# A change to a kernel

A Trainium2 kernel in raw Bass. Each change is traced through the code before it is run; then its result is given, and at the end why.

## The inputs

From the reference program:

~~~python
D_MODEL = 1024
BATCH = 1
SEQ = 1024
DEPTH = 1
DEC_BATCH = 8
DEC_SEQ = 1
PAST_LEN = 1024
PAGE_SIZE = 128
DA_HEADS = 4
DA_QK_DIM = 64
DA_V_DIM = 2 * DA_QK_DIM
FX_HEADS = 8
FX_DIM = 64
DA_Q_COLS = DA_HEADS * 2 * DA_QK_DIM
DA_K_COLS = DA_HEADS * 2 * DA_QK_DIM
DA_V_COLS = DA_HEADS * DA_V_DIM
FX_COLS = FX_HEADS * FX_DIM
D_IN = DA_Q_COLS + DA_K_COLS + DA_V_COLS + 3 * FX_COLS + FX_HEADS
MIX_WIDTH = DA_HEADS * DA_V_DIM + FX_HEADS * FX_DIM
D_FF = 2816
CONV_W = 3
ROPE_THETA = 10000.0
Q_BLOCK = 128
NORM_EPS = 1e-6
kernel_name = "hymba_diff_fox_convffn_step"
_drawn_inputs = setup_inputs
def setup_inputs(seed: int = 0) -> dict:
    key = jax.random.key(seed)
    ks = iter(jax.random.split(key, 40))
    f32 = jnp.float32
    nrm = lambda shape, s=1.0: jax.random.normal(next(ks), shape, f32) * s
    n_pages = PAST_LEN // PAGE_SIZE
    n_pool = (DEC_BATCH * n_pages * 5) // 4
    perm = jax.random.permutation(next(ks), n_pool)[:DEC_BATCH * n_pages]
    page_table = perm.reshape(DEC_BATCH, n_pages).astype(jnp.int32)
    return {
        "x_prompt": nrm((BATCH, SEQ, D_MODEL)),
        "x_sample": nrm((DEC_BATCH, DEC_SEQ, D_MODEL)),
        "cache_diff_k": nrm((DEPTH, n_pool, PAGE_SIZE, DA_HEADS, 2 * DA_QK_DIM)),
        "cache_diff_v": nrm((DEPTH, n_pool, PAGE_SIZE, DA_HEADS, DA_V_DIM)),
        "cache_fox_k": nrm((DEPTH, n_pool, PAGE_SIZE, FX_HEADS, FX_DIM)),
        "cache_fox_v": nrm((DEPTH, n_pool, PAGE_SIZE, FX_HEADS, FX_DIM)),
        "cache_fox_logf": jax.nn.log_sigmoid(3.0 + nrm((DEPTH, n_pool, PAGE_SIZE, FX_HEADS))),
        "state_ffn_conv": nrm((DEPTH, DEC_BATCH, CONV_W - 1, D_FF)),
        "page_table": page_table,
        "attn_pre_g": 1.0 + nrm((DEPTH, D_MODEL), 0.02),
        "w_in": nrm((DEPTH, D_MODEL, D_IN), D_MODEL ** -0.5),
        "b_f": 3.0 + nrm((DEPTH, FX_HEADS), 0.1),
        "lam_q1": nrm((DEPTH, DA_QK_DIM), 0.1),
        "lam_k1": nrm((DEPTH, DA_QK_DIM), 0.1),
        "lam_q2": nrm((DEPTH, DA_QK_DIM), 0.1),
        "lam_k2": nrm((DEPTH, DA_QK_DIM), 0.1),
        "subln_g": 1.0 + nrm((DEPTH, DA_V_DIM), 0.02),
        "w_o": nrm((DEPTH, MIX_WIDTH, D_MODEL), MIX_WIDTH ** -0.5),
        "attn_post_g": 1.0 + nrm((DEPTH, D_MODEL), 0.02),
        "ffn_pre_g": 1.0 + nrm((DEPTH, D_MODEL), 0.02),
        "w_gate": nrm((DEPTH, D_MODEL, D_FF), D_MODEL ** -0.5),
        "w_up": nrm((DEPTH, D_MODEL, D_FF), D_MODEL ** -0.5),
        "conv_w": nrm((DEPTH, CONV_W, D_FF), CONV_W ** -0.5),
        "conv_b": nrm((DEPTH, D_FF), 0.02),
        "w_down": nrm((DEPTH, D_FF, D_MODEL), D_FF ** -0.5),
        "ffn_post_g": 1.0 + nrm((DEPTH, D_MODEL), 0.02),
    }
def setup_inputs(seed=0):
    import zlib
    import numpy as np
    out = dict(_drawn_inputs(seed))
    spreads = {}
    factors = {'lam_q2': 8.0,
     'subln_g': 3.59,
     'attn_post_g': 3.51,
     'ffn_pre_g': 2.781,
     'conv_b': 5.025,
     'ffn_post_g': 16.997,
     'cache_fox_logf': 2.99}
    for name, (base, spread) in spreads.items():
        noise = np.random.default_rng([zlib.crc32(name.encode()), seed]).standard_normal(out[name].shape)
        drawn = base * np.exp(spread * noise) if base else spread * noise
        out[name] = __import__('jax').numpy.asarray(drawn.astype(out[name].dtype))
    for name, factor in factors.items():
        out[name] = (out[name] * factor).astype(out[name].dtype)
    return out
~~~

## The kernel

This version passes the check below. Parts that the changes do not touch are left out, as marked.

~~~python
import math
from contextlib import ExitStack
import numpy as np
import concourse.bass as bass
# ... lines 5 to 10 stand in the diff
AX = mybir.AxisListType.X
P = 128
D = 1024
KC = D // P
SEQ = 1024
NT = SEQ // P
DB = 8
TOK = SEQ + DB
THIRD = TOK // 3
# ... lines 20 to 23 left out
HD = 64
GRP = MAPS * HD
# ... lines 26 to 29 left out
SCALE = HD ** -0.5
NEG = -1e37
THETA = 10000.0
LO_ROW = 32
QA, KA, QF, KF, VA, VF = range(6)
# ... lines 35 to 40 left out
def shape_constants():
# ... lines 42 to 49 left out
    diff = i < HD
    c[:, C_HM:C_HM + GRP] = np.where(diff[:, None], (col[None, :] // P) == (m[:, None] // 2),
                                     (col[None, :] // HD) == m[:, None])
    c[:, C_SIGN] = ~diff | (m % 2 == 0)
    c[:, C_SIGN + 1] = diff & (m % 2 == 1)
    c[:, C_SELB:C_SELB + DB] = (i[:, None] % HD // MAPS) == np.arange(DB)[None, :]
    half = HD // 2
    inv = np.float32(THETA) ** (-np.arange(half, dtype=np.float32) / np.float32(half))
    for t in range(NT + 1):
        pos = (t * P + i if t < NT else np.full(P, PAST)).astype(np.float32)
        ang = (pos[:, None] * inv[None, :]).astype(np.float32).astype(np.float64)
        at = C_ROPE + t * P
        c[:, at:at + half] = c[:, at + half:at + HD] = np.cos(ang)
        c[:, at + HD:at + HD + half] = -np.sin(ang)
        c[:, at + HD + half:at + 2 * HD] = np.sin(ang)
    for h in range(MAPS):
        c[h, C_SELH + h * P:C_SELH + (h + 1) * P] = 1.0
        c[LO_ROW + h, C_SELH + h * P:C_SELH + (h + 1) * P] = 1.0
    return c
class Place:
# ... lines 70 to 76 stand in the diff
        return self.made[key]
    def _make(self, off, name, cols, dt):
        self.n += 1
        return self.nc.alloc_sbuf_tensor_at(f"{name}_{self.n}", [P, cols], dt, offset=self.base + off)
def view(tensor, **dims):
    names = list(dims)
    return tensor[:, :].rearrange("p (%s) -> p %s" % (" ".join(names), " ".join(names)),
# ... lines 84 to 96 stand in the diff
    ht_hi = view(place.at(R_HI, "ht_hi", KC * TOK, F32R), k=KC, t=TOK)
    ht_lo = view(place.at(R_LO, "ht_lo", KC * TOK, F32R), k=KC, t=TOK)
    ht_hi_f = ht_hi.bitcast(F32)
    ident = place.at(R_ID, "ident", P)
    o = R_FREE
    w_hi = view(place.at(o, "w_hi", 2 * KC * GRP, F32R), s=2, k=KC, n=GRP); o += 8 * KC * GRP
    w_lo = view(place.at(o, "w_lo", 2 * KC * GRP, F32R), s=2, k=KC, n=GRP); o += 8 * KC * GRP
    RAW = 3
    raw = view(place.at(o, "w_raw", RAW * 2 * GRP), s=RAW, k=2, n=GRP); o += 4 * RAW * 2 * GRP
# ... lines 106 to 110 left out
    assert o == R_ZS
# ... lines 112 to 117 left out
    assert o == R_SCORES
    scores = place.at(o, "scores", DB * PAGES * 16); o += 4 * DB * PAGES * 16
    qbc = view(place.at(o, "q_bc", 2 * 2 * GRP), s=2, n=2 * GRP); o += 16 * GRP
    small = place.at(R_SMALL, "small", 64)
# ... lines 122 to 128 left out
    sem = lambda n: io["ctx"].enter_context(nc.semaphore("a_" + n))
    consts_in, ssq_done, ms_done, rstd_done = map(sem, ["consts_in", "ssq_done", "ms_done", "rstd_done"])
    x_in = [sem("x_in0"), sem("x_in1")]
    xn_done, tr_done, hi_done, lo_done = map(sem, ["xn_done", "tr_done", "hi_done", "lo_done"])
    raw_in = [sem(f"raw_in{s}") for s in range(RAW)]
    w_hi_done, w_lo_done, proj_done, evac, rope_step = map(sem, ["w_hi_done", "w_lo_done", "proj_done", "evac", "rope_step"])
    z_done, z_copy = map(sem, ["z_done", "z_copy"])
    stored = [sem("stored0"), sem("stored1")]
    zs_stored, qs_stored = map(sem, ["zs_stored", "qs_stored"])
    qbc_in = [sem("qbc_in0"), sem("qbc_in1")]
    kp_in = [sem(f"kp_in{s}") for s in range(KP)]
    mult_done, red_done, zeroed = map(sem, ["mult_done", "red_done", "zeroed"])
    lf_in = sem("lf_in")
    lf = view(place.at(R_LF, "lf_pages", DB * PAGES * MAPS), g=DB * PAGES, h=MAPS)
    f_in, wf_done, f_done, f_step, f_stored = map(sem, ["f_in", "wf_done", "f_done", "f_step", "f_stored"])
    PS = io["PS"]
# ... lines 145 to 161 left out
    with nc.Block() as block:
        @block.sync
        def _(sp):
            sp.dma_start(ident[:, :], io["consts"][:, C_ID:C_ID + P]).then_inc(consts_in, 16)
# ... lines 166 to 170 left out
            def load_x(t):
# ... lines 172 to 174 left out
                src = io["x"][t * P:t * P + P, :] if t < NT else io["xs"]
                sp.dma_start(x_sb[0:n, t % 2, :], src).then_inc(x_in[t % 2], 16)
# ... lines 177 to 218 left out
        def _(pool):
# ... lines 220 to 222 left out
            for t in range(NS):
                n = P if t < NT else DB
                pool.wait_ge(ssq_done, t + 1)
                pool.tensor_scalar(ms[0:n, t:t + 1], ssq[0:n, t:t + 1], 1.0 / D, EPS, ALU.mult, ALU.add).then_inc(ms_done, 1)
# ... lines 227 to 232 left out
            for g in range(DB * PAGES):
# ... lines 234 to 237 left out
                pool.tensor_tensor(kpage[:, g % KP, :], kpage[:, g % KP, :], qbc[:, b % 2, :], ALU.mult).then_inc(mult_done, 1)
        @block.scalar
        def _(act):
            def square(t):
# ... lines 242 to 245 left out
                act.activation(junk[0:n, :], x_sb[0:n, t % 2, :], ACT.Square, accum_out=ssq[0:n, t:t + 1]).then_inc(ssq_done, 1)
            def hi_part(t):
                n = P if t < NT else DB
                for half in range(2):
                    act.wait_ge(tr_done, 2 * t + half + 1)
                    src = PS[:, 4 + 2 * (t % 2) + half, 0:4 * n].rearrange("p (k n) -> p k n", n=n)
                    dst = (ht_hi[:, 4 * half:4 * half + 4, t * P:t * P + n] if t < NT else
# ... lines 253 to 274 left out
            for j, (i, t) in enumerate(steps):
# ... lines 276 to 291 left out
                if t < NT:
                    def pending(i=i, t=t, j=j, slot=slot, blk=blk):
# ... lines 294 to 297 left out
                        dst = (io["q_dram"][t * P:(t + 1) * P, (blk == QF) * GRP:(blk == QF) * GRP + GRP]
# ... lines 299 to 320 left out
        def _(dve):
# ... lines 322 to 325 left out
            def lo_part(t):
                n = P if t < NT else DB
                for half in range(2):
                    dve.wait_ge(hi_done, 2 * t + half + 1)
                    src = PS[:, 4 + 2 * (t % 2) + half, 0:4 * n].rearrange("p (k n) -> p k n", n=n)
                    sl = slice(4 * half, 4 * half + 4)
                    if t < NT:
                        hi, dst = ht_hi_f[:, sl, t * P:t * P + n], ht_lo[:, sl, t * P:t * P + n]
                    else:
                        hi, dst = hsp[:, sl, 0:n].bitcast(F32), hsp[:, sl, LO_ROW:LO_ROW + n]
# ... lines 336 to 348 left out
            def w_split(q):
                i, pair = divmod(q, 4)
                dve.wait_ge(w_hi_done, q + 1)
                sl = (slice(None), i % 2, slice(2 * pair, 2 * pair + 2), slice(None))
# ... lines 353 to 357 left out
            for j, (i, t) in enumerate(steps):
# ... lines 359 to 362 left out
                if uses_zraw(i, t):
# ... lines 364 to 366 left out
                    src = zraw[0:n, j % 2, :]
                    if t == NT:
                        ins = dve.tensor_tensor(zs[0:DB, blk, :], PS[0:DB, j % 4, :], src, ALU.add)
                        if is_rope(i, t):
# ... lines 371 to 373 left out
                            src = zs[0:DB, blk, :]
                        else:
                            ins.then_inc(z_done, 1)
                    if is_rope(i, t):
# ... lines 378 to 387 left out
                        if t < NT:
# ... lines 389 to 391 left out
                            dst = zst[:, slot, :]
                        else:
                            dst = src
# ... lines 395 to 417 left out
        def _(pe):
# ... lines 419 to 453 left out
def decode(nc, io, place):
    ident = place.at(R_ID, "ident", P)
# ... lines 456 to 479 left out
    cols = place.at(o, "cols", 16); o += 64
# ... lines 481 to 483 left out
    PS = io["PS"]
# ... lines 485 to 487 left out
    sem = lambda n: io["ctx"].enter_context(nc.semaphore("d_" + n))
    consts_in, zeroed, v_step, fb_done, mt_done, nm_done, e_done, lc_done = map(
        sem, ["consts_in", "zeroed", "v_step", "fb_done", "mt_done", "nm_done", "e_done", "lc_done"])
    pads_ready, padded, sel_done, lam_step = map(sem, ["pads_ready", "padded", "sel_done", "lam_step"])
    vp_in = [sem(f"vp_in{s}") for s in range(VP)]
    v_used = sem("v_used")
    diag8 = ident[0:DB, 0:DB].rearrange("p (k b m) -> p k b m", k=1, m=1).to_broadcast([DB, 2, DB, MAPS])
    with nc.Block() as block:
        @block.sync
        def _(sp):
            sp.dma_start(consts[:, :], io["consts"][:, C_SUFFIX:C_ROPE]).then_inc(consts_in, 16)
            for n, name in enumerate(("lam_q1", "lam_k1", "lam_q2", "lam_k2")):
                sp.dma_start(lamv[:, n, :], io[name].to_broadcast([P, HD])).then_inc(consts_in, 16)
# ... lines 501 to 508 left out
        def _(pool):
            pool.memset(epad[:, :, :, :], 0.0).then_inc(zeroed, 1)
        @block.scalar
        def _(act):
            act.wait_ge(lam_step, 3)
            act.activation(lsum, lsum, ACT.Exp).then_inc(lam_step, 1)
            act.wait_ge(v_step, io["D_SUB"])
            act.activation(scores[:, :], scores[:, :], ACT.Exp).then_inc(e_done, 1)
            act.wait_ge(v_step, io["D_PN"])
            act.activation(npad[0:DB, :], npad[0:DB, :], ACT.Exp).then_inc(e_done, 1)
            act.wait_ge(zeroed, 1)
            act.wait_ge(e_done, 2)
            for b in range(DB):
                act.activation(epad[:, 1, b * PAGES:(b + 1) * PAGES, b * MAPS:(b + 1) * MAPS], sc5[:, 1, b, :, :], ACT.Copy).then_inc(padded, 1)
        @block.vector
        def _(dve):
            count = [0]
            def step(ins):
                ins.then_inc(v_step, 1)
                count[0] += 1
                dve.wait_ge(v_step, count[0])
# ... lines 530 to 543 left out
            for n in range(2):
                dve.tensor_tensor(lamv[:, 4 + n, :], lamv[:, 2 * n, :], lamv[:, 2 * n + 1, :], ALU.mult).then_inc(lam_step, 1)
            dve.wait_ge(lam_step, 2)
            dve.tensor_reduce(lsum, lamv[:, 4:6, :], AX, ALU.add).then_inc(lam_step, 1)
# ... lines 548 to 581 left out
            step(dve.tensor_scalar(coef, sgn[:, 1:2], small[:, 50:51], sgn[:, 0:1], ALU.mult, ALU.add))
            step(dve.tensor_tensor(coef, coef, l_r, ALU.mult))
            dve.wait_ge(v_used, DB * PAGES)
            step(dve.scalar_tensor_tensor(gated[:, :], DOUT, coef, hm, ALU.mult, ALU.mult))
            assert count[0] == io["D_GATED"]
            dve.wait_ge(sel_done, 1)
            step(dve.tensor_copy(osamp[0:DB, 0:GRP], OD[0:DB, :]))
            step(dve.tensor_copy(osamp[0:DB, GRP:], OF[0:DB, :]))
        @block.tensor
        def _(pe):
# ... lines 592 to 594 left out
            pe.matmul(fb3, suffix, lf[:, :, :], start=True, stop=False, skip_group_check=True)
            for d in range(1, PAGES):
                n = (PAGES - d) * MAPS
                pe.matmul(fb3[:, :, 0:n], ones, lf[:, :, d * MAPS:], start=False, stop=False, skip_group_check=True)
            pe.matmul(FB.rearrange("p (b n m) -> p b n m", b=DB, m=MAPS), ones[0:DB, :],
                      lfpad[0:DB, :].rearrange("p (b n m) -> p b n m", b=DB, n=1).to_broadcast([DB, DB, PAGES, MAPS]),
                      start=False, stop=True, skip_group_check=True).then_inc(fb_done, 1)
            pe.wait_ge(v_step, io["D_M1"])
            pe.transpose(MT[:, 0:P], m1[:, :], ident[:, :]).then_inc(mt_done, 1)
# ... lines 604 to 610 left out
            for k, g in enumerate((VA, VF)):
                pe.matmul(DOUT[k * HD:(k + 1) * HD, :], npad[0:DB, k * HD:(k + 1) * HD], zs[0:DB, g, :], start=True, stop=False,
                          skip_group_check=True)
            for g in range(DB * PAGES):
                pe.wait_ge(vp_in[g % VP], 32 * (g // VP + 1))
                for k in range(2):
                    ins = pe.matmul(DOUT[k * HD:(k + 1) * HD, :], epad[:, k, g, :], vpage[:, g % VP, k * GRP:(k + 1) * GRP],
                                    start=False, stop=(g == DB * PAGES - 1), skip_group_check=True)
                ins.then_inc(v_used, 1)
            pe.wait_ge(v_step, io["D_GATED"])
            for k, dst in ((0, OD), (1, OF)):
                ins = pe.matmul(dst[0:DB, :], selb[k * HD:(k + 1) * HD, :], gated[k * HD:(k + 1) * HD, :], start=True, stop=True)
            ins.then_inc(sel_done, 1)
def attend(nc, io, place):
    ident = place.at(R_ID, "ident", P)
    small = place.at(R_SMALL, "small", 64)
    neg_lam = small[:, 50:51]
    f_sb = place.at(R_F, "f_tmp", 3 * (NT + 1) * MAPS)
    o = 0
    ks = view(place.at(o, "k_split", 4 * SEQ, F32R), s=2, m=2, n=SEQ); o += 16 * SEQ
    qh = view(place.at(o, "q_hi", 4 * SEQ, F32R), s=2, m=2, n=SEQ); o += 16 * SEQ
    ql = view(place.at(o, "q_lo", 4 * SEQ, F32R), s=2, m=2, n=SEQ); o += 16 * SEQ
    vh = view(place.at(o, "v_hi", 2 * NT * P, F32R), s=2, t=NT, n=P); o += 8 * NT * P
    vl = view(place.at(o, "v_lo", 2 * NT * P, F32R), s=2, t=NT, n=P); o += 8 * NT * P
    assert o <= R_ID
    o = R_FREE
    o_all = view(place.at(o, "o_all", NT * D), t=NT, n=D); o += 4 * NT * D
    qd = view(place.at(o, "q_twice", 2 * 2 * NT * P), s=2, m=2, t=NT, n=P); o += 16 * NT * P
    kd = view(place.at(o, "k_twice", 2 * 2 * NT * P), s=2, m=2, t=NT, n=P); o += 16 * NT * P
# ... lines 640 to 652 stand in the diff
    lft, csum, ones = probs[0:MAPS, 0, :], probs[0:MAPS, 1, :], probs[0:MAPS, 2, :]
    PS = io["PS"]
    sem = lambda n: io["ctx"].enter_context(nc.semaphore("b_" + n))
# ... lines 656 to 665 stand in the diff
    for _, _, maps in jobs:
        maps_before.append(maps_before[-1] + len(maps))
    blocks_of = lambda t: [(c, min(4, t + 1 - c)) for c in range(0, t + 1, 4)]
    def prep_at(J):
        u = jobs[J][0]
        n = J - first_job[u]
        if u + 1 == UNITS or (u >= 4 and n % 2):
            return None
        return n if u < 4 else n // 2
    t_end, p_end, nb = [0] * NJ, [8] + [0] * (UNITS - 1), 8
    for J in range(NJ + 1):
        if J < NJ and prep_at(J) is not None:
            nb += 1
            p_end[jobs[J][0] + 1] = nb
        if J >= 1:
            nb += len(blocks_of(jobs[J - 1][1]))
            t_end[J - 1] = nb
# ... lines 683 to 688 left out
    with nc.Block() as block:
        @block.sync
        def _(sp):
            sp.dma_start(craw, io["consts"][:, C_ID:C_ID + 2 * P]).then_inc(consts_in, 16)
            sp.dma_start(selraw, io["consts"][:, C_SELH:C_SELH + MAPS * P]).then_inc(consts_in, 16)
            for u in range(UNITS):
                if u >= 2:
                    sp.wait_ge(t_done, p_end[u - 2])
                    sp.wait_ge(v_ready, u - 1)
                q, qc, k, v, kc = sources(u)
                for m in range(2):
                    for twice in range(2):
                        for dst, src, c in ((kd, k, kc), (qd, q, qc)):
                            sp.dma_start(dst[:, u % 2, m, :, twice * HD:(twice + 1) * HD],
                                         src[:, c + m * HD:c + (m + 1) * HD].rearrange("(t p) c -> p t c", p=P)).then_inc(load_in[u % 2], 16)
                sp.dma_start(vr[:, u % 2, :, :], v[:, kc:kc + P].rearrange("(t p) c -> p t c", p=P)).then_inc(load_in[u % 2], 16)
        @block.gpsimd
# ... lines 706 to 712 stand in the diff
            kind, m, half = prep_batch(n)
            return (ks, qh)[kind][:, u % 2, m, half * 512:(half + 1) * 512]
        @block.scalar
        def _(act):
            b = 0
            act.wait_ge(consts_in, 32)
            act.activation(cid[:, :], craw[:, 0:P], ACT.Copy).then_inc(consts_done, 1)
            act.activation(cmask[:, :], craw[:, P:2 * P], ACT.Copy).then_inc(consts_done, 1)
            act.activation(selh[:, :, :], selraw.rearrange("p (h n) -> p h n", n=P), ACT.Copy).then_inc(consts_done, 1)
            def prep_hi(n, u):
                nonlocal b
# ... lines 724 to 746 stand in the diff
                        M = maps_before[J] + (m if u < 4 else 0)
                        n = (t + 1) * P
# ... lines 749 to 775 stand in the diff
            steps = [0, 0, 0]
            def step(n, s, ins):
                ins.then_inc(s, 1)
                steps[n] += 1
                dve.wait_ge(s, steps[n])
            dve.wait_ge(lft_done, 1)
            step(0, cb_step, dve.tensor_copy(lft, PS[0:MAPS, 0:2, :].rearrange("p b c -> p (b c)")))
            dve.wait_ge(ones_done, 2)
            step(0, cb_step, dve.tensor_tensor_scan(csum, ones, lft, 0.0, ALU.mult, ALU.add))
            step(0, cb_step, dve.tensor_scalar(csum, csum, -1.0 / SCALE, None, ALU.mult))
            step(0, cb_step, dve.tensor_copy(cb[0:MAPS, :], csum))
            step(0, cb_step, dve.tensor_tensor(cb[LO_ROW:LO_ROW + MAPS, :], csum, cb[0:MAPS, :].bitcast(F32), ALU.subtract))
            def prep_lo(n, u):
# ... lines 789 to 795 stand in the diff
                else:
                    dve.tensor_tensor(ql[:, u % 2, m, cols], src, qh[:, u % 2, m, cols].bitcast(F32), ALU.subtract).then_inc(t_lo, 1)
# ... lines 798 to 821 stand in the diff
                    for m in maps:
                        M = maps_before[J] + (m if u < 4 else 0)
                        k = m if u < 4 else 0
# ... lines 825 to 843 stand in the diff
            for t in range(NT):
                ins = pe.transpose(PS[0:MAPS, t // 4, t % 4 * P:t % 4 * P + P], f_sb[:, t * MAPS:(t + 1) * MAPS], ident[:, :])
# ... lines 846 to 854 stand in the diff
                if n == 0:
                    pe.wait_ge(load_in[u % 2], 16 * 9 * (u // 2 + 1))
                dst = bank()
                for c in range(4):
                    ins = pe.transpose(dst[:, c * P:(c + 1) * P], (kd, qd)[kind][:, u % 2, m, 4 * half + c, :], ident[:, :])
                ins.then_inc(t_done, 1)
                b += 1
            def qk(J):
                u, t, maps = jobs[J]
                s = u % 2
                if J == first_job[u]:
                    pe.wait_ge(t_lo, p_end[u])
                for m in maps:
                    M = maps_before[J] + (m if u < 4 else 0)
                    if M >= 2:
                        pe.wait_ge(exp_done, M - 1)
                    elif M == 0:
                        pe.wait_ge(cb_step, 5)
# ... lines 873 to 891 stand in the diff
                    for k in range(nblk):
# ... lines 893 to 915 stand in the diff
                    if n is not None:
# ... lines 917 to 924 stand in the diff
    ht_lo = view(place.at(R_LO, "ht_lo", KC * TOK, F32R), k=KC, t=TOK)
    osamp = place.at(R_OS, "o_sample", 2 * GRP)
    o = R_FREE
    o_all = view(place.at(o, "o_all", NT * D), t=NT, n=D); o += 4 * NT * D
    w_hi = view(place.at(o, "wo_hi", KC * D, F32R), k=KC, n=D); o += 4 * KC * D
    w_lo = view(place.at(o, "wo_lo", KC * D, F32R), k=KC, n=D); o += 4 * KC * D
    hsp = view(place.at(o, "o_sample_t", KC * P, F32R), k=KC, m=P)
    raw = view(place.at(o, "wo_raw", 2 * 512), s=2, n=512); o += 4 * KC * P
# ... lines 933 to 940 left out
    st = view(place.at(o, "stat", 32 * 4), k=4, c=32); o += 512
    assert o <= 212800, o
    PS = io["PS"]
    sem = lambda n: io["ctx"].enter_context(nc.semaphore("c_" + n))
    consts_in, consts_done, zeroed, w_hi_done, w_lo_done = map(sem, ["consts_in", "consts_done", "zeroed", "w_hi_done", "w_lo_done"])
    raw_in, x_in = [[sem(f"{n}{s}") for s in range(2)] for n in ("raw_in", "x_in")]
    a_step, a_sum, a_rstd, a_norm = map(sem, ["a_step", "a_sum", "a_rstd", "a_norm"])
    pool_step, t_done, t_hi, t_lo, b_done = map(sem, ["pool_step", "t_done", "t_hi", "t_lo", "b_done"])
    y_copy, y_low, y_ready, y_sq, y_rstd, c_step, x2_done, x2_stored, x2_sq, x2_rstd, h_done = map(
        sem, ["y_copy", "y_low", "y_ready", "y_sq", "y_rstd", "c_step", "x2_done", "x2_stored", "x2_sq", "x2_rstd", "h_done"])
    NS = NT + 1
    rows = lambda t: P if t < NT else DB
    attn = lambda t: o_all[:, t, :] if t < NT else osamp[0:DB, :]
# ... lines 954 to 964 left out
    with nc.Block() as block:
        @block.sync
        def _(sp):
# ... lines 968 to 974 left out
            for t in range(NS + 1):
                if t < NS:
                    if t >= 2:
                        sp.wait_ge(x2_done, t - 1)
                    src = io["x"][t * P:(t + 1) * P, :] if t < NT else io["xs"]
                    sp.dma_start(xr[0:rows(t), t % 2, :], src).then_inc(x_in[t % 2], 16)
                if t >= 1:
                    u = t - 1
                    sp.wait_ge(x2_done, u + 1)
                    sp.dma_start(io["x2_dram"][u * P:u * P + rows(u), :], x2[0:rows(u), :]).then_inc(x2_stored, 16)
            sp.wait_ge(x2_stored, 16 * NS)
        @block.gpsimd
        def _(pool):
            n_step = 0
            def rstd(k, t, c, width, done):
# ... lines 990 to 992 left out
                pool.tensor_scalar(st[0:n, 1, cs], st[0:n, 0, cs], 1.0 / width, EPS, ALU.mult, ALU.add).then_inc(pool_step, 1)
                n_step += 1
                pool.wait_ge(pool_step, n_step)
                pool.tensor_tensor(st[0:n, 2, cs], st[0:n, 1, cs], st[0:n, 3, cs], ALU.pow).then_inc(done, 1)
            pool.memset(st[:, 3, :], -0.5).then_inc(zeroed, 1)
# ... lines 998 to 1010 left out
        def _(act):
            b = 0
            def hi(t, dst_of):
                nonlocal b
                n = rows(t)
                for half in range(2):
                    act.wait_ge(t_done, b + 1)
                    src = PS[:, 4 + b % 4, 0:4 * n].rearrange("p (k n) -> p k n", n=n)
                    act.activation(dst_of(half), src, ACT.Copy).then_inc(t_hi, 1)
                    b += 1
            for q in range(NW):
                act.wait_ge(raw_in[q % 2], 16 * (q // 2 + 1))
                act.activation(w_hi[:, q // 2, q % 2 * 512:q % 2 * 512 + 512], raw[:, q % 2, :], ACT.Copy).then_inc(w_hi_done, 1)
            for t in range(-1, NS + 1):
                u = t - 1
                if u >= 0:
# ... lines 1027 to 1031 left out
                    act.activation(yb[0:n, u % 2, :].rearrange("p (b c) -> p b c", b=2), psum[0:n], ACT.Copy).then_inc(y_copy, 1)
                    if u == NT:
                        act.activation(yb[0:n, 1 - u % 2, :].rearrange("p (b c) -> p b c", b=2), psum[LO_ROW:LO_ROW + DB], ACT.Copy).then_inc(y_low, 1)
# ... lines 1035 to 1040 left out
                    act.activation(x2[0:n, :], yb[0:n, u % 2, :], ACT.Square, accum_out=st[0:n, 0, 8 + u % 2:9 + u % 2]).then_inc(y_sq, 1)
# ... lines 1042 to 1047 left out
                if u >= 0:
                    act.wait_ge(x2_done, u + 1)
                    if u:
                        act.wait_ge(t_done, h_batch[u - 1] + 2)
                    act.activation(h[0:n, :], x2[0:n, :], ACT.Square, accum_out=st[0:n, 0, 10 + u % 2:11 + u % 2]).then_inc(x2_sq, 1)
                    hi(u, lambda half: ht_hi[:, 4 * half:4 * half + 4, u * P:u * P + n])
        @block.vector
        def _(dve):
            b = 0
            n_a, n_c = 0, 0
            def lo(t, hi_of, dst_of):
                nonlocal b
                n = rows(t)
                for half in range(2):
                    dve.wait_ge(t_hi, b + 1)
                    src = PS[:, 4 + b % 4, 0:4 * n].rearrange("p (k n) -> p k n", n=n)
                    dve.tensor_tensor(dst_of(half), src, hi_of(half).bitcast(F32), ALU.subtract).then_inc(t_lo, 1)
                    b += 1
            dve.wait_ge(consts_in, 48)
            dve.tensor_scalar(g_sub[:, :], g_sub[:, :], 1.0 - LAM_INIT, None, ALU.mult).then_inc(consts_done, 1)
            for q in range(NW):
                dve.wait_ge(w_hi_done, q + 1)
                sl = (slice(None), q // 2, slice(q % 2 * 512, q % 2 * 512 + 512))
                dve.tensor_tensor(w_lo[sl], raw[:, q % 2, :], w_hi[sl].bitcast(F32), ALU.subtract).then_inc(w_lo_done, 1)
            dve.wait_ge(consts_done, 1)
            for t in range(-1, NS + 1):
                u, v = t - 1, t + 1
                if v < NS:
                    n = rows(v)
                    src = attn(v)[:, 0:GRP]
# ... lines 1078 to 1094 left out
                if v < NS:
# ... lines 1096 to 1101 left out
                    if v < NT:
                        cols = slice(v * P, (v + 1) * P)
# ... lines 1104 to 1112 left out
        def _(pe):
# ... lines 1114 to 1146 left out
def ffn(nc, io, place):
    ident = place.at(R_ID, "ident", P)
# ... lines 1149 to 1153 left out
    a_hi = view(place.at(o, "act_hi", 4 * TOK, F32R), s=4, t=TOK); o += 16 * TOK
    a_lo = view(place.at(o, "act_lo", 4 * TOK, F32R), s=4, t=TOK); o += 16 * TOK
# ... lines 1156 to 1168 left out
    stat = view(place.at(o, "stat", 4 * 16), k=4, c=16); o += 256
# ... lines 1170 to 1172 left out
    bias = cst[:, :, 2 * DB + 3]
# ... lines 1174 to 1181 left out
    PS = io["PS"]
    sem = lambda n: io["ctx"].enter_context(nc.semaphore("e_" + n))
# ... lines 1184 to 1190 left out
    t_done, y_copy, y_sq, y_step, y_rstd, n_done, out_done = map(
        sem, ["t_done", "y_copy", "y_sq", "y_step", "y_rstd", "n_done", "out_done"])
# ... lines 1193 to 1195 left out
    rows = lambda t: P if t < NT else DB
# ... lines 1197 to 1201 left out
    with nc.Block() as block:
        @block.sync
        def _(sp):
# ... lines 1205 to 1227 left out
            for t in range(NS + 1):
# ... lines 1229 to 1232 left out
                if t >= 1:
                    u = t - 1
                    sp.wait_ge(out_done, u + 1)
                    dst = io["y"][u * P:(u + 1) * P, :] if u < NT else io["ys"]
# ... lines 1237 to 1245 left out
        def _(pool):
# ... lines 1247 to 1254 left out
            for f in range(FC + 2):
# ... lines 1256 to 1258 left out
                for q in down_halves(f):
                    pool.wait_ge(wdh, q + 1)
                    sl = (slice(None), q // 2 % 2, slice(q % 2 * 512, q % 2 * 512 + 512))
# ... lines 1262 to 1274 left out
        def _(act):
# ... lines 1276 to 1326 left out
        def _(dve):
            def sums(g):
                for n in range(PER):
# ... lines 1330 to 1334 left out
                    dst, src = acc[:, d, i * THIRD:(i + 1) * THIRD], PS[:, 6 + k % 2, 0:THIRD]
# ... lines 1336 to 1342 left out
            for f in range(FC):
# ... lines 1344 to 1355 left out
                for i in range(3):
                    cols = slice(i * THIRD, (i + 1) * THIRD)
# ... lines 1358 to 1376 left out
        def _(pe):
# ... lines 1378 to 1381 left out
            def unit(q):
# ... lines 1383 to 1385 left out
                for i in range(3):
                    if f:
                        pe.wait_ge((g_evac, mul_done)[up], 3 * (f - 1) + i + 1)
                    cols = slice(i * THIRD, (i + 1) * THIRD)
# ... lines 1390 to 1394 left out
            def down(g):
                pe.wait_ge(a_lo_done, 2 * g + 2)
                pe.wait_ge(wdl, 4 * g + 4)
                for n in range(PER):
# ... lines 1399 to 1404 left out
                    cols = slice(i * THIRD, (i + 1) * THIRD)
# ... lines 1406 to 1454 left out
def build(nc, io):
    with ExitStack() as ctx:
        io["ctx"] = ctx
        place = Place(nc, 16544)
        io["PS"] = ctx.enter_context(nc.psum_tensor("PS", [P, 8, 512], F32))
        io["pt_sb"] = nc.alloc_sbuf_tensor_at("pt_sb", [1, DB * PAGES], I32, offset=place.base + R_PT)
        io["q_dram"] = nc.dram_tensor("q_dram", (SEQ, 2 * GRP), F32).ap()
# ... lines 1462 to 1481 left out
    for name, _ in _OUTS:
# ... lines 1483 to 1486 left out
~~~

## The check

Each version is built for the chip and then run in the instruction-level simulator with its race detector on. The run must end, and the outputs must be finite and agree with the reference within bounds. A version can fail by a data race, a semaphore race, a deadlock, NaN or inf, wrong values, a read of memory that it has not written, or a refusal by the build. The simulator fills memory that was never written with NaN and refuses most reads of bytes that still belong to an earlier tile. The race detector takes semaphore waits and drains, with what follows from them, as order. Queue order serves between TensorE's matmuls and transposes, except in the row-tile case below; on another engine it does not order a compute instruction's write after an earlier compute instruction's read, whatever the distance. It also counts as data races, when nothing orders them, two engines on one PSUM bank and 32-partition quadrant, reads included; two matmuls from different row tiles of one tiling mode into one bank and quadrant; and two Pool instructions in which different Q7 cores both read or both write the same 16 partitions, the cores being counted from each operand's start partition. A wait on an engine's compute instruction covers its earlier compute instructions. Most reads of SBUF or PSUM bytes last written under another tensor's name are refused, padding included.

## Change 1, to the kernel above

~~~diff
--- before.py
+++ after.py
@@ -5,6 +5,7 @@
 from concourse import mybir
 F32 = mybir.dt.float32
 F32R = mybir.dt.float32r
+BF16 = mybir.dt.bfloat16
 I32 = mybir.dt.int32
 ALU = mybir.AluOpType
 ACT = mybir.ActivationFunctionType
@@ -70,7 +71,7 @@
     def __init__(self, nc, base):
         self.nc, self.base, self.n, self.made = nc, base, 0, {}
     def at(self, off, name, cols, dt=F32):
-        assert off + 4 * cols <= 212800, (name, off + 4 * cols)
+        assert off + (2 if dt == BF16 else 4) * cols <= 212800, (name, off + 4 * cols)
         key = (off, name, cols, dt)
         if key not in self.made:
             self.made[key] = self._make(off, name, cols, dt)
@@ -84,13 +85,14 @@
                              **{n: dims[n] for n in names[:-1]})
 HT_BYTES = 4 * KC * TOK
 R_HI, R_LO = 0, HT_BYTES
-R_ID = 2 * HT_BYTES
-R_SMALL = R_ID + 1024
+R_ID = 2 * HT_BYTES + 512
+R_SMALL = R_ID + 512
 R_F = R_SMALL + 256
 R_PT = R_F + 864
 R_OS = R_SMALL + 1408
 R_FREE = R_OS + 4 * D
 R_LF = R_OS + 1024
+R_OT = 4 * (12 * SEQ + 4 * SEQ)
 R_ZS = R_FREE + 4 * (4 * KC * GRP + 6 * GRP + 6 * GRP + (NT + 1) * P + KC * P)
 R_SCORES = R_ZS + 4 * (6 * GRP + 8 * GRP)
 def project(nc, io, place):
@@ -640,13 +642,14 @@
     vr = view(place.at(o, "v_raw", 2 * NT * P), s=2, t=NT, n=P); o += 8 * NT * P
     probs = view(place.at(o, "probs", 4 * SEQ), s=4, n=SEQ); o += 16 * SEQ
     asum = view(place.at(o, "a_sum", 2 * SEQ), s=2, n=SEQ); o += 8 * SEQ
-    ath = view(place.at(o, "a_hi", 2 * SEQ, F32R), s=2, n=SEQ); o += 8 * SEQ
-    atl = view(place.at(o, "a_lo", 2 * SEQ, F32R), s=2, n=SEQ); o += 8 * SEQ
+    ath = view(place.at(o, "a_hi", 4 * SEQ, F32R), s=2, k=NT, q=2 * P); o += 16 * SEQ
+    atl = view(place.at(o, "a_lo", 4 * SEQ, F32R), s=2, k=NT, q=2 * P); o += 16 * SEQ
+    ot = view(place.at(R_OT, "o_transposed", 2 * P), q=2, n=P)
     cb = place.at(o, "gate_sums", SEQ, F32R); o += 4 * SEQ
     selh = view(place.at(o, "sel_head", MAPS * P, F32R), h=MAPS, n=P); o += 4 * MAPS * P
-    cmask = place.at(o, "mask_r", P, F32R); o += 4 * P
-    cid = place.at(o, "ident_r", P, F32R); o += 4 * P
-    stat = view(place.at(o, "stat", 4 * 8), s=4, c=8); o += 128
+    cmask = place.at(o, "mask_bf", P, BF16); o += 2 * P
+    cid = place.at(o, "ident_bf", P, BF16); o += 2 * P
+    stat = view(place.at(o, "stat", 8 * 8), s=8, c=8); o += 256
     assert o <= 212800
     craw = asum[:, 0, 0:2 * P]
     selraw = probs[:, 3, :]
@@ -656,10 +659,12 @@
     load_in = [sem("load_in0"), sem("load_in1")]
     consts_in, consts_done, ones_done, lft_done, cb_step = map(sem, ["consts_in", "consts_done", "ones_done", "lft_done", "cb_step"])
     t_done, t_hi, t_lo, v_hi_done, v_ready = map(sem, ["t_done", "t_hi", "t_lo", "v_hi_done", "v_ready"])
+    zero_done, pv_copy, ot_done = map(sem, ["zero_done", "pv_copy", "ot_done"])
     qk_done, max_step, max_done, exp_done, a_step, a_ready, pv_done, o_done = map(
         sem, ["qk_done", "max_step", "max_done", "exp_done", "a_step", "a_ready", "pv_done", "o_done"])
     UNITS = 8
-    jobs = [(u, t, maps) for u in range(UNITS) for t in range(NT) for maps in ([(0, 1)] if u < 4 else [(0,), (1,)])]
+    jobs = [(u, 2 * g + t, maps) for u in range(UNITS) for g in range(NT // 2)
+            for maps in ([(0, 1)] if u < 4 else [(0,), (1,)]) for t in range(2)]
     NJ = len(jobs)
     first_job = [8 * u if u < 4 else 32 + 16 * (u - 4) for u in range(UNITS + 1)]
     maps_before = [0]
@@ -706,7 +711,18 @@
         def _(pool):
             pool.memset(cb[:, :].bitcast(F32), 0.0).then_inc(ones_done, 1)
             pool.memset(ones, 1.0).then_inc(ones_done, 1)
-            for u in range(UNITS):
+            for G in range(NJ // 2):
+                u, t, _ = jobs[2 * G]
+                if G >= 2:
+                    pool.wait_ge(pv_done, G - 1)
+                for x in (ath, atl):
+                    pool.memset(x[:, G % 2, t + 1, 0:P].bitcast(F32), 0.0).then_inc(zero_done, 1)
+                n = 2 * G - first_job[u]
+                if G and n != (4 if u < 4 else 6):
+                    continue
+                u = u + 1 if G else 0
+                if u == UNITS:
+                    continue
                 pool.wait_ge(v_hi_done, u + 1)
                 pool.tensor_tensor(vl[:, u % 2, :, :], vr[:, u % 2, :, :], vh[:, u % 2, :, :].bitcast(F32), ALU.subtract).then_inc(v_ready, 1)
         def hi_dst(n, u):
@@ -724,23 +740,34 @@
                 act.wait_ge(t_done, b + 1)
                 if n == 0 and u >= 2:
                     act.wait_ge(qk_done, maps_before[first_job[u - 1]])
-                act.activation(hi_dst(n, u), PS[:, 4 + b % 2, :], ACT.Copy).then_inc(t_hi, 1)
+                act.activation(hi_dst(n, u), PS[:, 4 + b % 3, :], ACT.Copy).then_inc(t_hi, 1)
                 b += 1
             def v_hi(u):
                 act.wait_ge(load_in[u % 2], 16 * 9 * (u // 2 + 1))
                 if u >= 2:
-                    act.wait_ge(pv_done, first_job[u - 1])
+                    act.wait_ge(pv_done, first_job[u - 1] // 2)
                 act.activation(vh[:, u % 2, :, :], vr[:, u % 2, :, :], ACT.Copy).then_inc(v_hi_done, 1)
-            def evac(J):
-                u, t, maps = jobs[J]
-                act.wait_ge(pv_done, J + 1)
-                w = P if u < 4 else HD
-                c = u * P + (0 if u < 4 else maps[0] * HD)
-                act.activation(o_all[:, t, c:c + w], PS[:, 6 + J % 2, 0:w], ACT.Copy, scale=stat[:, J % 4, 4:5]).then_inc(o_done, 1)
+            def evac(G):
+                w = P if jobs[2 * G][0] < 4 else HD
+                act.wait_ge(pv_done, G + 1)
+                if G:
+                    act.wait_ge(ot_done, G)
+                act.activation(ot[0:w, :, :].rearrange("p q n -> p (q n)"), PS[0:w, 7, 0:2 * P], ACT.Copy).then_inc(pv_copy, 1)
             for n in range(8):
                 prep_hi(n, 0)
             v_hi(0)
             for J in range(NJ + 3):
+                if J < NJ and prep_at(J) is not None:
+                    prep_hi(prep_at(J), jobs[J][0] + 1)
+                if 1 <= J <= NJ:
+                    G, half = divmod(J - 1, 2)
+                    for c, nblk in blocks_of(jobs[J - 1][1]):
+                        act.wait_ge(t_done, b + 1)
+                        if G >= 2:
+                            act.wait_ge(pv_done, G - 1)
+                        act.activation(ath[:, G % 2, c:c + nblk, half * P:(half + 1) * P],
+                                       PS[:, 4 + b % 3, 0:nblk * P].rearrange("p (k q) -> p k q", q=P), ACT.Copy).then_inc(t_hi, 1)
+                        b += 1
                 if J < NJ:
                     u, t, maps = jobs[J]
                     for m in maps:
@@ -749,27 +776,16 @@
                         act.wait_ge(max_done, M + 1)
                         if J >= 2:
                             act.wait_ge(t_done, t_end[J - 2])
-                            act.wait_ge(a_ready, J - 1)
+                            if jobs[J - 2][0] < 4:
+                                act.wait_ge(a_ready, J - 1)
                         k = m if u < 4 else 0
                         act.activation(probs[:, 2 * (J % 2) + k, 0:n], PS[:, 2 * (M % 2):2 * (M % 2) + 2, :].rearrange("p b c -> p (b c)")[:, 0:n],
-                                       ACT.Exp, bias=stat[:, J % 4, k:k + 1], scale=SCALE,
-                                       accum_out=stat[:, J % 4, 2 + k:3 + k]).then_inc(exp_done, 1)
-                    if J >= 3:
-                        evac(J - 3)
-                    n = prep_at(J)
-                    if n is not None:
-                        prep_hi(n, u + 1)
+                                       ACT.Exp, bias=stat[:, J % 8, k:k + 1], scale=SCALE,
+                                       accum_out=stat[:, J % 8, 2 + k:3 + k]).then_inc(exp_done, 1)
                     if J - first_job[u] == 4 and u + 1 < UNITS:
                         v_hi(u + 1)
-                elif J - 3 < NJ:
-                    evac(J - 3)
-                if 1 <= J <= NJ:
-                    for c, nblk in blocks_of(jobs[J - 1][1]):
-                        act.wait_ge(t_done, b + 1)
-                        if J >= 3:
-                            act.wait_ge(pv_done, J - 2)
-                        act.activation(ath[:, (J - 1) % 2, c * P:(c + nblk) * P], PS[:, 4 + b % 2, 0:nblk * P], ACT.Copy).then_inc(t_hi, 1)
-                        b += 1
+                if J >= 3 and J % 2:
+                    evac((J - 3) // 2)
         @block.vector
         def _(dve):
             b = 0
@@ -789,7 +805,7 @@
                 nonlocal b
                 kind, m, half = prep_batch(n)
                 dve.wait_ge(t_hi, b + 1)
-                src, cols = PS[:, 4 + b % 2, :], slice(half * 512, (half + 1) * 512)
+                src, cols = PS[:, 4 + b % 3, :], slice(half * 512, (half + 1) * 512)
                 if kind == 0:
                     dst = ks[HD:, u % 2, m, cols]
                     dve.tensor_tensor(dst, src[HD:, :], dst.bitcast(F32), ALU.subtract).then_inc(t_lo, 1)
@@ -798,24 +814,26 @@
                 b += 1
             for n in range(8):
                 prep_lo(n, 0)
-            for J in range(NJ + 1):
-                if J >= 1:
-                    u, t, maps = jobs[J - 1]
-                    st = stat[:, (J - 1) % 4, :]
-                    n = (t + 1) * P
+            def rows_out(G):
+                u, t, maps = jobs[2 * G]
+                w = P if u < 4 else HD
+                c = u * P + (0 if u < 4 else maps[0] * HD)
+                dve.wait_ge(ot_done, G + 1)
+                for half in range(2):
+                    dve.tensor_scalar(o_all[:, t + half, c:c + w], PS[:, 7, (2 + half) * P:(2 + half) * P + w],
+                                      stat[:, (2 * G + half) % 8, 4:5], None, ALU.mult).then_inc(o_done, 1)
+            for J in range(NJ + 4):
+                if 1 <= J <= NJ and jobs[J - 1][0] < 4:
+                    st = stat[:, (J - 1) % 8, :]
+                    n = (jobs[J - 1][1] + 1) * P
                     dve.wait_ge(exp_done, maps_before[J])
-                    if J >= 5:
-                        dve.wait_ge(o_done, J - 4)
-                    if u < 4:
-                        step(1, a_step, dve.reciprocal(st[:, 4:6], st[:, 2:4]))
-                        step(1, a_step, dve.scalar_tensor_tensor(st[:, 6:7], st[:, 2:3], neg_lam, st[:, 5:6], ALU.mult, ALU.mult))
-                        if J >= 3:
-                            dve.wait_ge(t_done, t_end[J - 3])
-                        p0 = 2 * ((J - 1) % 2)
-                        dve.scalar_tensor_tensor(asum[:, (J - 1) % 2, 0:n], probs[:, p0 + 1, 0:n], st[:, 6:7], probs[:, p0, 0:n],
-                                                 ALU.mult, ALU.add).then_inc(a_ready, 1)
-                    else:
-                        dve.reciprocal(st[:, 4:5], st[:, 2:3]).then_inc(a_ready, 1)
+                    step(1, a_step, dve.reciprocal(st[:, 4:6], st[:, 2:4]))
+                    step(1, a_step, dve.scalar_tensor_tensor(st[:, 6:7], st[:, 2:3], neg_lam, st[:, 5:6], ALU.mult, ALU.mult))
+                    if J >= 3:
+                        dve.wait_ge(t_done, t_end[J - 3])
+                    p0 = 2 * ((J - 1) % 2)
+                    dve.scalar_tensor_tensor(asum[:, (J - 1) % 2, 0:n], probs[:, p0 + 1, 0:n], st[:, 6:7], probs[:, p0, 0:n],
+                                             ALU.mult, ALU.add).then_inc(a_ready, 1)
                 if J < NJ:
                     u, t, maps = jobs[J]
                     n = (t + 1) * P
@@ -825,19 +843,25 @@
                         dve.wait_ge(qk_done, M + 1)
                         if J >= 4:
                             dve.wait_ge(exp_done, maps_before[J - 3])
-                        step(2, max_step, dve.tensor_reduce(stat[:, J % 4, 6 + k:7 + k], PS[:, 2 * (M % 2):2 * (M % 2) + 2, :].rearrange("p b c -> p (b c)")[:, 0:n],
+                        step(2, max_step, dve.tensor_reduce(stat[:, J % 8, 6 + k:7 + k], PS[:, 2 * (M % 2):2 * (M % 2) + 2, :].rearrange("p b c -> p (b c)")[:, 0:n],
                                                             AX, ALU.max))
-                        dve.tensor_scalar(stat[:, J % 4, k:k + 1], stat[:, J % 4, 6 + k:7 + k], -SCALE, None, ALU.mult).then_inc(max_done, 1)
+                        dve.tensor_scalar(stat[:, J % 8, k:k + 1], stat[:, J % 8, 6 + k:7 + k], -SCALE, None, ALU.mult).then_inc(max_done, 1)
                     n = prep_at(J)
                     if n is not None:
                         prep_lo(n, u + 1)
-                if J >= 1:
+                if 1 <= J <= NJ:
                     for c, nblk in blocks_of(jobs[J - 1][1]):
                         dve.wait_ge(t_hi, b + 1)
-                        sl = slice(c * P, (c + nblk) * P)
-                        dve.tensor_tensor(atl[:, (J - 1) % 2, sl], PS[:, 4 + b % 2, 0:nblk * P], ath[:, (J - 1) % 2, sl].bitcast(F32),
+                        G, half = divmod(J - 1, 2)
+                        sl = (slice(None), G % 2, slice(c, c + nblk), slice(half * P, (half + 1) * P))
+                        dve.tensor_tensor(atl[sl], PS[:, 4 + b % 3, 0:nblk * P].rearrange("p (k q) -> p k q", q=P), ath[sl].bitcast(F32),
                                           ALU.subtract).then_inc(t_lo, 1)
                         b += 1
+                if 1 <= J <= NJ and jobs[J - 1][0] >= 4:
+                    dve.wait_ge(exp_done, maps_before[J])
+                    dve.reciprocal(stat[:, (J - 1) % 8, 4:5], stat[:, (J - 1) % 8, 2:3]).then_inc(a_ready, 1)
+                if J >= 4 and J % 2 == 0:
+                    rows_out((J - 4) // 2)
         @block.tensor
         def _(pe):
             b = 0
@@ -846,9 +870,9 @@
             ins.then_inc(lft_done, 1)
             pe.wait_ge(consts_done, 3)
             def bank():
-                if b >= 2:
-                    pe.wait_ge(t_lo, b - 1)
-                return PS[:, 4 + b % 2, :]
+                if b >= 3:
+                    pe.wait_ge(t_lo, b - 2)
+                return PS[:, 4 + b % 3, :]
             def prep(n, u):
                 nonlocal b
                 kind, m, half = prep_batch(n)
@@ -873,19 +897,23 @@
                     rows = slice(t * P, (t + 1) * P)
                     for half in range(t // 4 + 1):
                         n = min(512, (t + 1) * P - half * 512)
-                        keys = slice(half * 512, half * 512 + n)
+                        w = max(n, 2 * P)
+                        keys = slice(half * 512, half * 512 + w)
                         dst = PS[:, 2 * (M % 2) + half, :]
-                        pe.matmul(dst[:, 0:n], qh[:, s, m, rows], ks[:, s, m, keys], start=True, stop=False, skip_group_check=True)
+                        pe.matmul(dst[:, 0:w], qh[:, s, m, rows], ks[:, s, m, keys], start=True, stop=False, skip_group_check=True)
                         if half == t // 4:
                             pe.matmul(dst[:, n - P:n], cid[:, :], cmask[:, :], start=False, stop=False, skip_group_check=True)
                         if u >= 4:
-                            pe.matmul(dst[:, 0:n], selh[:, 2 * (u - 4) + m, :], cb[:, keys], start=False, stop=False, skip_group_check=True)
-                        ins = pe.matmul(dst[:, 0:n], ql[:, s, m, rows], ks[:, s, m, keys], start=False, stop=True, skip_group_check=True)
+                            pe.matmul(dst[:, 0:w], selh[:, 2 * (u - 4) + m, :], cb[:, keys], start=False, stop=False, skip_group_check=True)
+                        ins = pe.matmul(dst[:, 0:w], ql[:, s, m, rows], ks[:, s, m, keys], start=False, stop=True, skip_group_check=True)
                     ins.then_inc(qk_done, 1)
             def turn(J):
                 nonlocal b
                 u, t, maps = jobs[J]
-                pe.wait_ge(a_ready, J + 1)
+                if u < 4:
+                    pe.wait_ge(a_ready, J + 1)
+                else:
+                    pe.wait_ge(exp_done, maps_before[J + 1])
                 src = asum[:, J % 2, :] if u < 4 else probs[:, 2 * (J % 2), :]
                 for c, nblk in blocks_of(t):
                     dst = bank()
@@ -893,23 +921,30 @@
                         ins = pe.transpose(dst[:, k * P:(k + 1) * P], src[:, (c + k) * P:(c + k + 1) * P], ident[:, :])
                     ins.then_inc(t_done, 1)
                     b += 1
-            def pv(J):
-                u, t, maps = jobs[J]
-                pe.wait_ge(t_lo, t_end[J])
-                if J == first_job[u]:
+            def pv(G):
+                u, t, maps = jobs[2 * G]
+                pe.wait_ge(t_lo, t_end[2 * G + 1])
+                pe.wait_ge(zero_done, 2 * G + 2)
+                if 2 * G == first_job[u]:
                     pe.wait_ge(v_ready, u + 1)
-                if J >= 2:
-                    pe.wait_ge(o_done, J - 1)
+                if G:
+                    pe.wait_ge(o_done, 2 * G)
                 w = P if u < 4 else HD
                 c = 0 if u < 4 else maps[0] * HD
-                for k in range(t + 1):
-                    for n, (a, v) in enumerate(((ath, vh), (ath, vl), (atl, vh))):
-                        ins = pe.matmul(PS[:, 6 + J % 2, 0:w], a[:, J % 2, k * P:(k + 1) * P], v[:, u % 2, k, c:c + w],
-                                        start=(k == 0 and n == 0), stop=(k == t and n == 2))
+                for k in range(t + 2):
+                    for n, (v, x) in enumerate(((vh, ath), (vh, atl), (vl, ath))):
+                        ins = pe.matmul(PS[0:w, 7, 0:2 * P], v[:, u % 2, k, c:c + w], x[:, G % 2, k, :],
+                                        start=(k == 0 and n == 0), stop=(k == t + 1 and n == 2))
                 ins.then_inc(pv_done, 1)
+            def turn_back(G):
+                w = P if jobs[2 * G][0] < 4 else HD
+                pe.wait_ge(pv_copy, G + 1)
+                for half in range(2):
+                    ins = pe.transpose(PS[:, 7, (2 + half) * P:(2 + half) * P + w], ot[0:w, half, :], ident[0:w, 0:w])
+                ins.then_inc(ot_done, 1)
             for n in range(8):
                 prep(n, 0)
-            for J in range(NJ + 2):
+            for J in range(NJ + 4):
                 if J < NJ:
                     qk(J)
                     n = prep_at(J)
@@ -917,8 +952,10 @@
                         prep(n, jobs[J][0] + 1)
                 if 1 <= J <= NJ:
                     turn(J - 1)
-                if J >= 2:
-                    pv(J - 2)
+                if J >= 4 and J % 2 == 0:
+                    turn_back((J - 4) // 2)
+                if J >= 3 and J % 2 and J - 3 < NJ:
+                    pv((J - 3) // 2)
 def merge(nc, io, place):
     ident = place.at(R_ID, "ident", P)
     ht_hi = view(place.at(R_HI, "ht_hi", KC * TOK, F32R), k=KC, t=TOK)
~~~

### Trace

1. Hunks in order.
- BF16 is added and the size assert in `Place.at` becomes dtype-aware.
- `R_ID` moves up 512 bytes, `R_SMALL` is `R_ID + 512`, and `R_OT` is new.
- `attend` allocations: `ath`/`atl` doubled to [2, 8, 256], new `ot`, bf16 `cmask`/`cid`, `stat` with 8 slots.
- Three semaphores are added: `zero_done`, `pv_copy`, `ot_done`. Jobs are paired.
- Pool: two memsets per pair, with the `vl` split moved into the pair loop.
- ACT: three transpose banks (4 to 6), hi copies ahead of the exp, and `evac` into `ot`.
- DVE: `rows_out`, a later reciprocal for u>=4, `J % 8`.
- PE: `bank()` over three banks, widened `w`, swapped PV operands into bank 7, `turn_back`.

2. Space. 2*HT_BYTES = 66048, so `R_ID` = 66560 and `R_SMALL` = 67072, the old value. `ident` takes 512 bytes and ends there. The low buffers use 3*16384 + 2*8192 = 65536 = `R_OT`; `ot` takes 1024 bytes and ends at 66560. `R_FREE` = 67072+1408+4096 = 72576. Adding o_all gives 105344, qd 121728, kd 138112, vr 146304, probs 162688, asum 170880, ath 187264, atl 203648, cb 207744, selh 211840, cmask 212096, cid 212352, stat 212608. This is below 212800.

3. Is mixing bf16 and F32R in one score group legal? The mask matmul has both operands bf16, each written by an ACT Copy under its own name, and PSUM accumulates fp32. -1e37 is within bf16 range, and exp of it is 0. Both operands share one dtype, so the instruction stands.

4. Widened scores. At t=0, w=256 reads keys 0:256; at t=4, half 1, n=128 reads 512:768. `pe.wait_ge(t_lo, p_end[u])` at the unit's first job covers all 1024 keys. `cb` is memset, and rows 0..7 and 32..39 are written before M=0 through `cb_step` 5. Max and exp read only 0:n, so the extra columns stay unused.

5. Jobs. NJ = 32+64 = 96, with 48 pairs. For u<4 the order stays 0..7. For u>=4 it is (0,m0),(1,m0),(0,m1),(1,m1),(2,m0)... A pair shares u and maps and has an even first t. `first_job` still matches.

6. Does the three-bank rotation leave a conflict? PE batch b waits `t_lo` b-2, so batch b-3 has been read by DVE, which itself waited for ACT's `t_hi`. ACT may read b+1 while DVE reads b, in different banks. Batch order is prep then turn on all three engines. In one trip PE issues at most three batches; the last, b+2, needs `t_lo` = b, which is earlier trips' work. Initial `lft` uses banks 0 and 1, not 4 to 6.

7. New ACT order, trip J: hi for job J-1 before exp(J). It needs turn(J-1). For u<4 that needs `a_ready` J, the first DVE work of trip J, which needs exp(J-1). For u>=4 turn waits on exp(J-1) directly. Neither needs exp(J), so no cycle forms.

8. PV and evacuation, bank 7. pv(G) is issued at PE trip 2G+3 and needs `t_lo` of job 2G+1 (DVE trip 2G+2) and `o_done` 2G (rows_out(G-1), DVE trip 2G+2). evac(G) is at ACT trip 2G+3, turn_back(G) at PE trip 2G+4, rows_out(G) at DVE trip 2G+4. Last: pv(47) at 97, evac(47) at 97, turn_back(47) and rows_out(47) at 98. The ranges NJ+3 and NJ+4 reach them. The chain pv_done, pv_copy, ot_done, o_done puts one engine at a time on bank 7. `ot` reuse is held by `act.wait_ge(ot_done, G)`.

9. Shapes. `v` [128 keys, w] stationary and x [128, 256] moving give [w, 256]. Each transposed half gives [128 queries, w] in columns 256.. or 384.., 128 or 64 wide. `ident[0:w, 0:w]` matches. With w=64 only `ot[0:64]` is written and read. Starting pv(G+1) clears bits of bank 7, but the transposed results are already read.

10. Zero block. Query tile t writes key blocks 0..t in half 0; tile t+1 writes 0..t+1 in half 1. pv reads blocks 0..t+1, so half 0 of block t+1 is the missing piece, and Pool memsets it in both arrays. `zero_done` reaches 2G+2 before pv(G). Could the memset collide with a stale ACT or DVE write of pair G-2? Pool waits `pv_done` G-1, and pv(G-2) waited on `t_lo`. In the other direction ACT waits `pv_done` G-1 before refilling, and DVE follows `t_hi`. Both directions have an edge.

11. Pool's `vl`. G=0 splits unit 0. For u=0, n=4 is G=2 and splits unit 1, waiting `v_hi_done` 2 from ACT trip 4. For u=4, n=6 is G=19 and splits unit 5, with v_hi(5) at trip 36. u=7 skips. Total 8 increments. The memset stands ahead of the wait, so pv(G) is not held. The new `pv_done, first_job[u-1] // 2` waits for all pairs of unit u-2, the last user of the `vh` slot; `vl` follows through `v_hi_done`.

12. Dropped waits: for u>=4 nobody waits on `a_ready`. Does rows_out read column 4 unordered after the reciprocal on the same engine? The Trainium skill's Vector engine page says the DRAIN does not make a same-engine read-after-write safe. Reciprocal of job 2G+1 is in trip 2G+2. Trip 2G+3's `step(2, max_step...)` makes DVE wait on its own later instruction, covering it. At the tail, reciprocal 95 (trip 96) precedes rows_out(46), whose `o_done` 94 gates pv(47), and `ot_done` 48 returns to DVE. The edge exists there too.

13. The other direction: rows_out(G) reads slot 2G%8, and the reciprocal of job 2G+8 rewrites it at trip 2G+9 or soon after. rows_out(G+1) at trip 2G+6 waits `ot_done` G+2, behind pv(G+1), behind `o_done` 2G+2. Columns 0..3 and 6 are ordered by `exp_done`, `max_done` and the `t_hi` chain.

14. `probs` reuse: exp(J) waits `t_end[J-2]`, and `a_ready` when job J-2 is u<4. J=32 and 33 still wait 31 and 32; from 34 only PE reads `probs`. `asum` keeps its `t_end[J-3]` wait.

15. Weighing. Each new buffer, count and bank has a closing edge on the printed lines. The riskiest new access is rows_out's read of `stat` column 4 after the unwaited reciprocal, closed by `step(2, max_step...)` and, at the tail, by `pe.wait_ge(o_done, 2 * G)`. What remains is left-out users of the 512 bytes around `R_ID`. A clean run is the forecast.

Verdict before the run: it passes the check (chance of passing: 85 in 100).

### Result

The version passed the check.

## Why change 1 passed

A near version read memory that it had not written, or went out of bounds:

~~~text
RuntimeError: Attempt to read data for sbuf tensor ident_3_52 (id: 9) accessed memory that's potentially conflicting with
  - o_transposed_49_5539 (line 81, 
~~~

From that version to this one (the hunks that bear on the fault; 10 others are left out):

~~~diff
--- before.py
+++ after.py
@@ -86,6 +86,6 @@
 HT_BYTES = 4 * KC * TOK
 R_HI, R_LO = 0, HT_BYTES
-R_ID = 2 * HT_BYTES
-R_SMALL = R_ID + 1024
+R_ID = 2 * HT_BYTES + 512
+R_SMALL = R_ID + 512
 R_F = R_SMALL + 256
 R_PT = R_F + 864
~~~

The easiest place to break was the boundary between the new `ot` and the long-lived `ident`. `R_OT = 4 * (12 * SEQ + 4 * SEQ)` is 65536. `ot` takes 2 * 128 * 4 = 1024 bytes per partition, so it ends at 66560. With `HT_BYTES` = 33024, the near version's `R_ID = 2 * HT_BYTES` put `ident` at 66048 to 66560, entirely inside `ot`.

The evacuation writes `ot`. After that, `pe.transpose` in `turn`, `prep` or `turn_back` reads `ident`, which no printed line of `attend` reloads. The message names both tensors: a read of `ident_3_52` met bytes held by `o_transposed_49_5539`. It does not name the instruction, so which transpose read first is only likely to be one of these.

`R_ID = 2 * HT_BYTES + 512` starts `ident` at 66560, exactly where `ot` ends. `R_SMALL = R_ID + 512` stays at 67072, exactly where `ident` ends, so everything placed above keeps its address. The deciding rule is the checker's: most reads of bytes last written under another tensor's name are refused. It is stated with the check and seen in the message. The two address formulas decide whether it applies.

On a chip. No chip run of this version is shown, and a pass in the simulator leaves that open.

The trace in hindsight. The forecast was right. Step 2 decided it. It puts `R_ID` at 66560, `R_SMALL` at 67072 and the end of `ot` at 66560, and all three recount, as does the total of 212608 against 212800. It did not say what an unmoved `ident` would suffer, and step 15 ranked the `stat` column 4 read as riskier.



Step 15's doubt about left-out users of the 512 bytes around `R_ID` rested on unprinted lines. The pass settles it for the simulator. The pass also settles the bf16 mask matmul inside the F32R group (step 3) and the order around bank 7 (step 8), again only for the simulator.

To carry over. When a change places a new buffer at a hand-computed offset beside a constant that outlives the phase, add up the start and end bytes of both. Then check that moving the constant leaves the next region's start unchanged.
